# A change to a kernel

A Trainium2 kernel in raw Bass. Each change is traced through the code before it is run; then its result is given, and at the end why.

## The inputs

From the reference program:

~~~python
D_MODEL = 2048
BATCH = 1
SEQ = 256
DEPTH = 1
N_MEM = 256
MEM_HEADS = 4
MEM_HD = 256
BRANCH_WIDTH = 1024
MEM_WIDTH = MEM_HEADS * MEM_HD
HG_HEADS = 8
HG_DK = 128
HG_DV = 128
HG_WIDTH = HG_HEADS * HG_DK
HG_CHUNK = 64
MLA_HEADS = 8
MLA_Q_RANK = 512
MLA_KV_RANK = 512
MLA_NOPE = 128
MLA_ROPE = 64
MLA_V = 128
MLA_QK = MLA_NOPE + MLA_ROPE
MLA_WIDTH = MLA_HEADS * MLA_V
ROPE_THETA = 10000.0
Q_BLOCK = 128
N_BRANCH = 3
D_FF = -(-8 * D_MODEL // (3 * 256)) * 256
ALPHA = (2.0 * DEPTH) ** 0.25
BETA = (8.0 * DEPTH) ** -0.25
LN_EPS = 1e-5
RMS_EPS = 1e-6
IN_SPLITS = (HG_WIDTH, HG_WIDTH, HG_WIDTH, HG_WIDTH, HG_WIDTH,
             MLA_Q_RANK, MLA_KV_RANK, MLA_ROPE, MEM_WIDTH, N_BRANCH * D_MODEL)
IN_WIDTH = sum(IN_SPLITS)
kernel_name = "hybrid_hgrn2_mla_memory_deepnorm_encoder"
_drawn_inputs = setup_inputs
def setup_inputs(seed: int = 0) -> dict:
    key = jax.random.key(seed)
    ks = jax.random.split(key, 24)
    f32 = jnp.float32
    L = DEPTH
    def nrm(k, shape, scale):
        return jax.random.normal(k, shape, f32) * scale
    def gain(k, shape):
        return 1.0 + 0.02 * jax.random.normal(k, shape, f32)
    return {
        "x": nrm(ks[0], (BATCH, SEQ, D_MODEL), 1.0),
        "mem": nrm(ks[1], (BATCH, N_MEM, D_MODEL), 1.0),
        "positions": jnp.tile(jnp.arange(SEQ, dtype=jnp.int32)[None, :], (BATCH, 1)),
        "ln_emb_g": gain(ks[2], (D_MODEL,)),
        "ln_emb_b": nrm(ks[3], (D_MODEL,), 0.02),
        "hgrn_lb_logits": nrm(ks[4], (2, DEPTH + 1, HG_WIDTH), 0.5),
        "w_in": nrm(ks[5], (L, D_MODEL, IN_WIDTH), D_MODEL ** -0.5),
        "hgrn_norm_g": gain(ks[6], (L, HG_DV)),
        "mla_g_cq": gain(ks[7], (L, MLA_Q_RANK)),
        "mla_g_ckv": gain(ks[8], (L, MLA_KV_RANK)),
        "mla_w_uq": nrm(ks[9], (L, MLA_Q_RANK, MLA_HEADS * MLA_QK), MLA_Q_RANK ** -0.5),
        "mla_w_ukv": nrm(ks[10], (L, MLA_KV_RANK, MLA_HEADS * (MLA_NOPE + MLA_V)), MLA_KV_RANK ** -0.5),
        "mem_w_kv": nrm(ks[11], (L, D_MODEL, 2 * MEM_WIDTH), D_MODEL ** -0.5),
        "w_branch": nrm(ks[12], (L, N_BRANCH, BRANCH_WIDTH, D_MODEL), BETA * BRANCH_WIDTH ** -0.5),
        "w_o": nrm(ks[13], (L, D_MODEL, D_MODEL), BETA * D_MODEL ** -0.5),
        "ln1_g": gain(ks[14], (L, D_MODEL)),
        "ln1_b": nrm(ks[15], (L, D_MODEL), 0.02),
        "w_ffn_gate": nrm(ks[16], (L, D_MODEL, D_FF), D_MODEL ** -0.5),
        "w_ffn_up": nrm(ks[17], (L, D_MODEL, D_FF), D_MODEL ** -0.5),
        "w_ffn_down": nrm(ks[18], (L, D_FF, D_MODEL), BETA * D_FF ** -0.5),
        "ln2_g": gain(ks[19], (L, D_MODEL)),
        "ln2_b": nrm(ks[20], (L, D_MODEL), 0.02),
    }
def setup_inputs(seed=0):
    import zlib
    import numpy as np
    out = dict(_drawn_inputs(seed))
    spreads = {}
    factors = {'mem': 3.369,
     'ln_emb_b': 2.709,
     'hgrn_lb_logits': 8.0,
     'hgrn_norm_g': 177.424,
     'mla_g_cq': 8.0,
     'mla_g_ckv': 8.0,
     'mla_w_uq': 3.732,
     'mla_w_ukv': 3.011,
     'mem_w_kv': 3.171,
     'ln1_g': 2.673,
     'ln2_g': 24.731,
     'ln2_b': 24.382,
     'ln1_b': 6.073}
    for name, (base, spread) in spreads.items():
        noise = np.random.default_rng([zlib.crc32(name.encode()), seed]).standard_normal(out[name].shape)
        drawn = base * np.exp(spread * noise) if base else spread * noise
        out[name] = __import__('jax').numpy.asarray(drawn.astype(out[name].dtype))
    for name, factor in factors.items():
        out[name] = (out[name] * factor).astype(out[name].dtype)
    return out
~~~

## The kernel

This version passes the check below. Parts that the changes do not touch are left out, as marked.

~~~python
from contextlib import ExitStack
import numpy as np
import concourse.bass as bass
from concourse import mybir
F32 = mybir.dt.float32
F32R = mybir.dt.float32r
I32 = mybir.dt.int32
ALU = mybir.AluOpType
ACT = mybir.ActivationFunctionType
P = 128
D = 2048
T = 256
TT = T // P
KD = D // P
# ... lines 15 to 19 left out
NOPE, ROPE, VD = 128, 64, 128
HALF = ROPE // 2
MEM_HEADS, MEM_HD = 4, 256
DFF = 5632
KF = DFF // P
PIECE = 2048
FF_COLUMNS = DFF // 512
SQ = 32
QUADS = P // SQ
# ... lines 29 to 37 left out
PHASES = [("mem_k", 8), ("mem_v", 8), ("c_q", 4), ("c_kv", 4), ("f_fw", 8), ("f_bw", 8), ("q_hg", 8), ("i_hg", 8),
          ("uq_nope", 2), ("uq_rope", 1), ("uk", 2), ("uv", 2), ("k_rope", 1), ("q_mem", 8), ("g_hg", 8),
          ("gates", 48), ("branch", 24), ("w_o", 16), ("ffn", 88), ("down", 44)]
FIRST = {}
PIECES = 0
for _name, _count in PHASES:
# ... lines 44 to 50 stand in the diff
for _name, _count in PHASES:
    GROUP[_name] = _g
    _g += GROUPS[_name]
TWO_BY_256 = ("c_q", "c_kv", "gates", "branch", "ffn")
SPLIT = ("mem_k", "f_fw", "f_bw", "q_hg", "q_mem", "g_hg")
LOW = {}
for _name in SPLIT:
    for _k in range(GROUPS[_name]):
# ... lines 59 to 65 stand in the diff
EARLY_PARTS = [(n, HALF_PIECE * h) for n in range(EARLY) for h in range(2)]
MEM_PARTS = [slice(4 * c, 4 * c + 4) for c in range(4)]
# ... lines 68 to 70 left out
STATS_SLOT, NORM_SLOT = 6, 8
CONST_SLOT = 16
FOUR_BLOCKS = [FIRST["uq_nope"], FIRST["uq_nope"] + 1, FIRST["uq_rope"], FIRST["uk"], FIRST["uk"] + 1]
# ... lines 74 to 79 left out
class Nth:
    def __init__(self, c, i=None, step=0):
        self.c, self.i, self.step = c, i, step
    def __add__(self, k):
        return Nth(self.c + k, self.i, self.step)
    def at(self, m):
        assert self.step % m == 0
        return self.c % m
    def over(self, m):
        assert self.step % m == 0
        return self.c // m if self.i is None else self.i * (self.step // m) + self.c // m
    def value(self):
        return self.over(1)
def hg_count(pair, step):
    return 11 * pair + (step if step < 10 else 10)
def encoder_program(nc, stream, mem_t, x, pos, ln_rows, lb_logits, hg_gain, c_gains, inv_freq, identity, level_masks,
                    head_mask, out):
    scratch = nc.dram_tensor("scratch", (UNITS, P, 512), F32, kind="Internal").ap()
    h_scratch = nc.dram_tensor("h_scratch", (T, D), F32, kind="Internal").ap()
    turned_scratch = nc.dram_tensor("turned_scratch", (2, TT * QUADS, P, P), F32, kind="Internal").ap()
    merged_scratch = nc.dram_tensor("merged_scratch", (4, TT * QUADS, P, P), F32, kind="Internal").ap()
# ... lines 101 to 103 left out
    def at(name, kb, shape, dt=F32):
        return nc.alloc_sbuf_tensor_at(name, [P] + shape, dt, offset=base + int(kb * KB))
    raw = at("raw", 0, [4, PIECE])
    weight_lo = at("weight_lo", 0, [4, PIECE], F32R)
    weight_hi = at("weight_hi", 32, [4, PIECE], F32R)
    act_both = at("act_both", 64, [KD, 2, T], F32R)
    act_hi, act_lo = act_both[:, :, 0, :], act_both[:, :, 1, :]
# ... lines 111 to 147 left out
    k_rope = at("k_rope", 180, [2, T])
# ... lines 149 to 171 left out
    product = at("product", 128, [TT, 512])
    merged_blocks = at("merged_blocks", 136, [TT * QUADS, P])
# ... lines 174 to 185 stand in the diff
    lb = small[:, 32:48].rearrange("p (d h) -> p d h", d=2)
# ... lines 187 to 200 left out
    with ExitStack() as ctx:
        pair = [ctx.enter_context(nc.psum_tensor(f"pair{i}", [P, 2, 512], F32)) for i in range(2)]
        side = [ctx.enter_context(nc.psum_tensor(f"side{i}", [P, 512], F32)) for i in range(4)]
        def sem(name):
            return ctx.enter_context(nc.semaphore(name))
# ... lines 206 to 211 left out
        piece_used = sem("piece_used")
        pair_free = [sem(f"pair_free{i}") for i in range(2)]
# ... lines 214 to 229 left out
        h_done = sem("h_done")
# ... lines 231 to 233 left out
        turned_l = sem("turned_l")
# ... lines 235 to 284 left out
        m_in = sem("m_in")
# ... lines 286 to 292 stand in the diff
        z_in = [sem(f"z_in{i}") for i in range(4)]
        rows1_in = sem("rows1_in")
        rows2_in = sem("rows2_in")
        ff_h = sem("ff_h")
        ff_l = sem("ff_l")
# ... lines 298 to 309 left out
        def raw_of(n):
            return (extra_raw if extra(n) else raw)[:, n.at(4), :]
# ... lines 312 to 315 left out
        def landed(n):
            if extra(n):
                return extra_in[n.at(4)], 16
            return raw_full[n.at(4)], (Nth(n.c // 4, n.i, n.step // 4).value() + (0 if past_extra(n) else 1) - (1 if n.at(4) < EARLY else 0)) * 16
        def past_extra(n):
# ... lines 321 to 326 stand in the diff
            g = g if isinstance(g, Nth) else Nth(g)
            eng.wait_ge(pair_free[g.at(2)], g.over(2) + 1)
# ... lines 329 to 332 left out
        def _(sp):
            def phase(name, pattern, **sizes):
                return stream[FIRST[name]:FIRST[name] + dict(PHASES)[name]].rearrange(pattern, **sizes)
# ... lines 336 to 367 left out
            def loads(a, b):
                rounds = (b - a) // 4
                if rounds > 1 and (b <= FIRST["c_q"] or FIRST["f_fw"] <= a and b <= FIRST["gates"]):
                    with sp.Fori(0, rounds) as i:
                        for j in range(4):
                            load(Nth(a + j, i, 4))
                    a += 4 * rounds
                for n in range(a, b):
                    load(Nth(n))
# ... lines 377 to 490 left out
            for j in (15, 11):
                load(Nth(first + j))
# ... lines 493 to 524 stand in the diff
                    sp.wait_ge(out_rows, 4 * t + j + 1)
                    sp.dma_start(out[t * P:(t + 1) * P, part], z[:, t, part]).then_inc(out_done, 16)
            sp.wait_ge(out_done, 16 * 4 * TT)
        @block.gpsimd
        def _(pool):
            pool.memset(ones[:], 1.0).then_inc(ones_set, 1)
            def hg_pack_k(p, s):
                k = hg_count(p, s)
                dst = k_hat[:, k % 2]
# ... lines 534 to 545 left out
                if s == 0:
                    pool.tensor_tensor(dst, pre_c[:], pre_d[:], ALU.add).then_inc(hg_packed_k, 1)
                    return
                w = 1 << (s - 1)
                for hand, src in ((0, pre_c), (1, pre_d)):
                    last = pool.tensor_copy(
                        dst.rearrange("p h (b e c) -> p (h b) e c", e=2, c=w)[:, :, hand, :],
                        src[:].rearrange("p h (b e c) -> p (h b) e c", e=2, c=w)[:, :, hand, :])
                last.then_inc(hg_packed_k, 1)
            for n in range(HG_SLOT, HG_END + 1):
# ... lines 556 to 561 stand in the diff
            def chain(ins):
                steps[0] += 1
                ins.then_inc(act_step, 1)
                act.wait_ge(act_step, steps[0])
            def split_hi(n):
                act.wait_ge(*landed(n))
                act.activation(hi_of(n), raw_of(n), ACT.Copy).then_inc(extra_h if extra(n) else h_ready, 1)
            def ended(n):
                act.wait_ge(piece_used, n.value() if isinstance(n, Nth) else n)
# ... lines 571 to 617 left out
            def load_table(func):
                act.activation(spare, hgain, func)
# ... lines 620 to 803 left out
            load_table(ACT.Silu)
# ... lines 805 to 829 stand in the diff
        @block.vector
        def _(dve):
            steps = [0]
            def chain(ins):
                steps[0] += 1
                ins.then_inc(dve_step, 1)
                dve.wait_ge(dve_step, steps[0])
            def split_lo(n):
                if extra(n):
                    dve.wait_ge(extra_h, n.c - FIRST["w_o"] - 11)
                else:
                    dve.wait_ge(h_ready, nth_split(n))
                dve.tensor_tensor(lo_of(n), raw_of(n), hi_of(n).bitcast(F32), ALU.subtract)\
                   .then_inc(extra_l if extra(n) else l_ready, 1)
# ... lines 844 to 878 left out
            def squares(blocks, t, rows, done):
                dst = blocks.rearrange("p (m t) (b k) -> p t k m b", t=TT, k=4)[:, t]
                ins = dve.transpose(dst, rows.rearrange("p (k m b) -> p k m b", k=4, m=QUADS))
                if t == TT - 1:
                    ins.then_inc(done, 1)
# ... lines 884 to 1168 left out
            def last_residual(g, k):
                t = k % 2
                zc = z[:, t, 3 * 512:4 * 512]
                ins = dve.scalar_tensor_tensor(out=zc, in0=zc, scalar=ALPHA, in1=pair[g % 2][:, t, :], op0=ALU.mult,
# ... lines 1173 to 1201 left out
            dve.wait_ge(piece_used, n + 16)
# ... lines 1203 to 1208 left out
            norm_part(1, 2, z, ln1_rows, h_done)
            lo_of_turned(5, 8)
            norm_part(1, 3, z, ln1_rows, h_done)
# ... lines 1212 to 1250 stand in the diff
                zc = z[:, 1, c * 512:(c + 1) * 512]
                dve.tensor_tensor(zc, zc, ln2_rows[:, 0, c * 512:(c + 1) * 512], ALU.mult).then_inc(z_gained, 1)
            dve.wait_ge(tile_summed, 2)
            last_residual(g0 + 3, 4)
# ... lines 1255 to 1261 stand in the diff
            chain(dve.scalar_tensor_tensor(out=v, in0=v, scalar=mv[:, 1, 0:1], in1=ln2_rows[:, 0, 3 * 512:4 * 512],
                                           op0=ALU.subtract, op1=ALU.mult))
            invert_root(5)
            for c in LAST_ORDER[1]:
# ... lines 1266 to 1268 left out
                dve.scalar_tensor_tensor(out=z[:, 1, part], in0=side[c][:] if c < 3 else v, scalar=rstd[:, 1:2],
                                         in1=ln2_rows[:, 1, part], op0=ALU.mult, op1=ALU.add).then_inc(out_rows, 1)
        @block.tensor
        def _(pe):
            def begin(n):
                if extra(n):
                    pe.wait_ge(extra_l, n.c - FIRST["w_o"] - 11)
                else:
                    pe.wait_ge(l_ready, nth_split(n))
            def begin_group(g):
                g = g if isinstance(g, Nth) else Nth(g)
                if g.c >= 2:
                    wait_taken(pe, g + -2)
# ... lines 1282 to 1313 left out
            def features_by_three(n, out, width, column, kts, k0, hi, lo, first, last):
                w_hi = hi_of(n).rearrange("p (k c) -> p k c", c=width)
                w_lo = lo_of(n).rearrange("p (k c) -> p k c", c=width)
                for k in range(kts):
                    f = slice(column, column + P)
                    a = k0 + k
                    pe.matmul(out, w_hi[:, k, f], hi[:, a, :], start=first and k == 0, stop=False)
                    pe.matmul(out, w_hi[:, k, f], lo[:, a, :], start=False, stop=False)
# ... lines 1322 to 1328 stand in the diff
                begin(n)
                for t in tiles:
                    out = pair[g % 2][:, t, :].rearrange("p (h c) -> p h c", h=2)
                    for k in range(4):
                        tok = slice(t * P, (t + 1) * P)
                        pe.matmul(out, hi[:, k0 + k, tok], w_hi[:, k, :], start=first and k == 0, stop=False)
                        pe.matmul(out, hi[:, k0 + k, tok], w_lo[:, k, :], start=False, stop=False)
                        mm = pe.matmul(out, lo[:, k0 + k, tok], w_hi[:, k, :], start=False, stop=last and k == 3)
# ... lines 1337 to 1344 left out
            def t_piece(n, g, quarter, quarters, hi, lo, between=None):
                if quarter == 0:
                    begin_group(g)
                g = g.at(2) if isinstance(g, Nth) else g
                first, last = quarter == 0, quarter == quarters - 1
                if between:
                    tokens(n, g, 4 * quarter, hi, lo, first, last, (0,))
                    between()
                    mm = tokens(n, g, 4 * quarter, hi, lo, first, last, (1,))
                else:
                    mm = tokens(n, g, 4 * quarter, hi, lo, first, last)
                mm.then_inc(piece_used, 1)
            def tile_by_tile(n, g, count, quarters, hi, lo, between=None):
# ... lines 1358 to 1364 stand in the diff
                                between(q)
                    if t == 0:
                        mm.then_inc(tile_summed, 1)
            def four_blocks(n, g, hi, lo, k0):
                begin(n)
                for b in range(4):
# ... lines 1371 to 1373 left out
                    if b == 1:
                        mm.then_inc(two_blocks, 1)
                mm.then_inc(piece_used, 1)
# ... lines 1377 to 1535 left out
            tile_by_tile(FIRST["w_o"] + 16, GROUP["w_o"] + 3, 4, 4, act_hi, act_lo, turn_first_tile)
# ... lines 1537 to 1539 left out
            for t in range(TT):
                for q in range(4):
                    pe.wait_ge(turned_l, 8 + 4 * t + q + 1)
                    mm = tokens(Nth(n + q), g % 2, 4 * q, act_hi, act_lo, q == 0, q == 3, (t,))
                    if t == 1:
                        mm.then_inc(piece_used, 1)
                    if (t, q) in turn_after:
# ... lines 1547 to 1560 stand in the diff
            pe.wait_ge(mean_spread, 1)
            for c in range(3):
                pe.matmul(side[c][:], mean_diag[:], ln2_rows[:, 0, c * 512:(c + 1) * 512], start=False, stop=True)\
                  .then_inc(centred, 1)
def _pieces(inputs):
    w_in, w_uq, w_ukv = inputs["w_in"][0], inputs["mla_w_uq"][0], inputs["mla_w_ukv"][0]
    w_mem, w_branch, w_o = inputs["mem_w_kv"][0], inputs["w_branch"][0], inputs["w_o"][0]
    w_gate, w_up, w_down = inputs["w_ffn_gate"][0], inputs["w_ffn_up"][0], inputs["w_ffn_down"][0]
    at, begin = 0, {}
# ... lines 1570 to 1581 left out
    def tokens(w, c0, width, quarters=4):
        for c in range(c0, c0 + width, 512):
            for q in range(quarters):
                yield cut(w, 4 * q, 4, slice(c, c + 512))
# ... lines 1586 to 1603 left out
    yield cut(w_in, 0, KD, np.tile(begin["k_rope"] + np.arange(ROPE), 2))
# ... lines 1605 to 1621 left out
    stream = np.empty((PIECES, P, PIECE), np.float32)
    n = 0
    for n, piece in enumerate(_pieces(inputs)):
        stream[n] = piece
# ... lines 1626 to 1654 left out
~~~

## The check

Each version is built for the chip and then run in the instruction-level simulator with its race detector on. The run must end, and the outputs must be finite and agree with the reference within bounds. A version can fail by a data race, a semaphore race, a deadlock, NaN or inf, wrong values, a read of memory that it has not written, or a refusal by the build. The simulator fills memory that was never written with NaN and refuses most reads of bytes that still belong to an earlier tile.

## Change 1, to the kernel above

~~~diff
--- before.py
+++ after.py
@@ -44,7 +44,7 @@
     FIRST[_name] = PIECES
     PIECES += _count
 GROUPS = {"mem_k": 4, "mem_v": 2, "q_mem": 4, "g_hg": 4, "f_fw": 4, "f_bw": 4, "q_hg": 4, "i_hg": 2, "c_q": 1, "c_kv": 1,
-          "uq_nope": 4, "uq_rope": 2, "uk": 4, "uv": 2, "k_rope": 1, "gates": 12, "branch": 12, "w_o": 4, "ffn": 22,
+          "uq_nope": 4, "uq_rope": 2, "uk": 4, "uv": 2, "k_rope": 1, "gates": 12, "branch": 12, "w_o": 4, "ffn": 2,
           "down": 4}
 GROUP = {}
 _g = 0
@@ -59,7 +59,14 @@
         LOW[GROUP[_name] + _k] = len(LOW)
 U_KM, U_VM, U_QM, U_G, U_GATES = 0, 4, 8, 12, 16
 LOOK = 2
-FF_SLOT = 5
+BLOCKS, PLAIN, PRODUCTS, TAKEN = 5, 8, 14, 6
+RING_FFN = 8
+DOWN = FIRST["ffn"] + RING_FFN
+SKIPPED = FIRST["down"] - DOWN
+END = PIECES - SKIPPED
+W_A, W_D, W_B, W_E, W_F, W_H, W_G0, W_G1 = range(8)
+WEIGHT = (W_A, W_D, W_B, W_E, W_F, W_H, W_A, W_D, W_B, W_E, W_F, W_G0, W_G1, W_H)
+F_A5, F_S2, F_N4, F_S3 = range(4)
 EARLY = 3
 HALF_PIECE = PIECE // 2
 LAST_ORDER = ((0, 1, 2, 3), (3, 0, 1, 2))
@@ -174,12 +181,20 @@
     merged_land = at("merged_land", 140, [2, 4 * T])
     z = at("z", 196, [TT, D])
     ln1_rows = at("ln1_rows", 104, [2, D])
-    ff_hi = at("ff_hi", 104, [KF, T], F32R)
-    ff_lo = at("ff_lo", 148, [KF, T], F32R)
-    ff_land = at("ff_land", 96.5, [4 * T])
-    ff_blocks = at("ff_blocks", 192, [TT * QUADS, P])
-    silu = at("silu", 212, [TT, 512])
-    ff = at("ff", 216, [TT, 512])
+    ff_both = at("ff_both", 104, [FF_COLUMNS, 2, 4, T], F32R)
+    ff_blocks = at("ff_blocks", 216, [TT * QUADS, P])
+    ff_land = [at(f"ff_land{i}", kb, [4 * T]) for i, kb in enumerate((136, 140, 192, 208, 212))]
+    silu = at("silu", 208, [2, TT, 512])
+    sums = at("sums", 96.5, [3, 512])
+    sum_more = at("sum_more", 220, [512])
+    second = at("second", 56, [PIECE])
+    part_raw = at("part_raw", 104, [6, PIECE])
+    part_lo = at("part_lo", 104, [6, PIECE], F32R)
+    part_hi = at("part_hi", 152, [3, PIECE], F32R)
+    act_sum = at("act_sum", 136, [KD, T])
+    form_raw = at("form_raw", 176, [4, 8, P])
+    form_lo = at("form_lo", 176, [4, 8, P], F32R)
+    form_hi = at("form_hi", 192, [4, 8, P], F32R)
     def cols(a, b):
         return small[:, a:b]
     lbl = small[:, 0:32].rearrange("p (d l h) -> p d l h", d=2, l=2)
@@ -286,7 +301,26 @@
         ff_made = sem("ff_made")
         ff_turned = sem("ff_turned")
         ff_out = sem("ff_out")
-        ff_in = sem("ff_in")
+        ff_in = [sem(f"ff_in{i}") for i in range(5)]
+        part_in = [sem(f"part_in{i}") for i in range(8)]
+        part_sum = sem("part_sum")
+        third_sum = sem("third_sum")
+        part_h = sem("part_h")
+        part_l = sem("part_l")
+        part_used = sem("part_used")
+        bank_read = sem("bank_read")
+        first_copied = sem("first_copied")
+        plain_in = [sem(f"plain_in{i}") for i in range(3)]
+        plain_h = sem("plain_h")
+        plain_l = sem("plain_l")
+        plain_used = sem("plain_used")
+        gate_taken = sem("gate_taken")
+        act_summed = sem("act_summed")
+        form_made = sem("form_made")
+        form_h = sem("form_h")
+        form_l = sem("form_l")
+        z_out = sem("z_out")
+        z_back = sem("z_back")
         merged_sum = sem("merged_sum")
         merged_h = sem("merged_h")
         merged_l = sem("merged_l")
@@ -321,6 +355,29 @@
             return n.c >= FIRST["ffn"]
         def nth_split(n):
             return (n + (1 - EARLY - (EXTRA if past_extra(n) else 0))).value()
+        def part_of(w):
+            return part_raw[:, w, :] if w < W_G0 else raw[:, 3, :] if w == W_G0 else second[:]
+        def part_lo_of(w):
+            return part_lo[:, w, :] if w < W_G0 else weight_lo[:, 3, :] if w == W_G0 else weight_hi[:, 3, :]
+        def part_ready(eng, p, j):
+            w, s = WEIGHT[j], j // 6 if j < 12 else 1
+            first = 3 * (2 * p + s)
+            if w == W_D:
+                eng.wait_ge(part_sum, first + 1)
+            elif w == W_F:
+                eng.wait_ge(part_sum, first + 2)
+            elif w == W_B:
+                eng.wait_ge(third_sum, 16 * (2 * p + s + 1))
+            elif w == W_H:
+                eng.wait_ge(part_sum, first + 3)
+            else:
+                eng.wait_ge(part_in[w], 16 * ((p if w >= W_G0 else 2 * p + s) + 1))
+        def plain_slot(m):
+            return (m + 2) % 3
+        def s_pair(t):
+            return pair[GROUP["ffn"] % 2][:, t, :]
+        def plain_pair():
+            return pair[(GROUP["ffn"] + 1) % 2]
         def unit_at(n, later):
             return ATTN_SLOTS.index(n - later) if n - later in ATTN_SLOTS else None
         def wait_taken(eng, g):
@@ -493,32 +550,122 @@
             for r in range(2):
                 gain_and_bias(ln1_rows, 2, r, rows1_in)
                 load(Nth(FIRST["ffn"] + r))
-            loads(FIRST["ffn"] + 2, FIRST["ffn"] + 8)
+            loads(FIRST["ffn"] + 2, FIRST["ffn"] + 4)
+            def ffn_part(column, m, q):
+                half = 4 * 256
+                src = phase("ffn", "(c h m f) p e -> m f c p h e", h=2, m=2, f=2)[m, q // 2][column]
+                return src[:, :, q % 2 * half:(q % 2 + 1) * half]
+            def load_part(p, s, w):
+                c0 = 2 * p + 1
+                column, q = {W_A: (c0, s), W_B: (c0 + 1, s), W_E: (c0 + 1, 2 + s), W_G0: (c0, 2), W_G1: (c0, 3)}[w]
+                sp.dma_start(part_of(w).rearrange("p (h c) -> p h c", h=2), ffn_part(column, 1, q)).then_inc(part_in[w], 16)
+            def load_plain(p, j):
+                m = PLAIN * p + j
+                if m >= 3:
+                    sp.wait_ge(plain_used, m - 2)
+                sp.dma_start(raw[:, plain_slot(m), :].rearrange("p (h c) -> p h c", h=2),
+                             ffn_part(2 * p + 1 + j // 4, 0, j % 4)).then_inc(plain_in[plain_slot(m)], 16)
+            def load_down(m):
+                n = Nth(DOWN + m)
+                if m >= 4:
+                    sp.wait_ge(piece_used, n.c - 3)
+                sp.dma_start(raw_of(n), stream[FIRST["down"] + m]).then_inc(landed(n)[0], 16)
             def save_ff(c):
                 sp.wait_ge(ff_turned, c + 1)
                 sp.dma_start(ff_scratch[c].rearrange("m p e -> p m e"), ff_blocks[:]).then_inc(ff_out, 16)
             def fetch_ff(c):
+                i = c if c < 2 else 2 + (c - 2) % 3
                 sp.wait_ge(ff_out, 16 * (c + 1))
-                if c:
-                    sp.wait_ge(ff_l, c)
+                if c >= 5:
+                    sp.wait_ge(ff_l, c - 2)
                 for m in range(QUADS):
                     src = ff_scratch[c, TT * m:TT * m + TT].rearrange("t (i a) e -> a (t i) e", i=QUADS)
-                    dst = ff_land[SQ * m:SQ * m + SQ].rearrange("p (s e) -> p s e", e=P)
-                    sp.dma_start(dst, src).then_inc(ff_in, 16)
-            for c in range(1, 11):
-                for j in range(8):
-                    load(Nth(FIRST["ffn"] + 8 * c + j))
-                    if j == 4:
-                        save_ff(c - 1)
-                    if j == 5:
-                        fetch_ff(c - 1)
-            loads(FIRST["down"], FIRST["down"] + 4)
-            sp.wait_ge(piece_used, FIRST["down"])
+                    dst = ff_land[i][SQ * m:SQ * m + SQ].rearrange("p (s e) -> p s e", e=P)
+                    sp.dma_start(dst, src).then_inc(ff_in[i], 16)
+            first = FIRST["ffn"]
+            sp.wait_ge(piece_used, first)
+            load_part(0, 0, W_B)
+            load_part(0, 0, W_E)
+            loads(first + 4, first + 6)
+            sp.wait_ge(h_done, 16)
+            load_part(0, 0, W_A)
+            loads(first + 6, first + 8)
+            for t in range(TT):
+                sp.dma_start(h_scratch[t * P:(t + 1) * P, :], z[:, t, :]).then_inc(z_out, 16)
+            sp.wait_ge(piece_used, first + 5)
+            load_plain(0, 1)
+            sp.wait_ge(piece_used, first + 6)
+            load_plain(0, 2)
+            sp.wait_ge(piece_used, first + 7)
+            load_plain(0, 0)
+            sp.wait_ge(piece_used, first + 8)
+            load_part(0, 0, W_G0)
+            load_part(0, 1, W_G1)
+            for p in range(BLOCKS):
+                done = PRODUCTS * p
+                sp.wait_ge(part_used, done + 1)
+                load_part(p, 1, W_A)
+                save_ff(2 * p - 1 if p else 0)
+                load_plain(p, 3)
+                sp.wait_ge(part_used, done + 3)
+                load_part(p, 1, W_B)
+                if p:
+                    save_ff(2 * p)
+                load_plain(p, 4)
+                sp.wait_ge(part_used, done + 4)
+                load_part(p, 1, W_E)
+                load_plain(p, 5)
+                load_plain(p, 6)
+                if p == BLOCKS - 1:
+                    break
+                sp.wait_ge(part_used, done + 7)
+                load_part(p + 1, 0, W_A)
+                load_plain(p, 7)
+                sp.wait_ge(part_used, done + 9)
+                load_part(p + 1, 0, W_B)
+                sp.wait_ge(part_used, done + 10)
+                load_part(p + 1, 0, W_E)
+                load_plain(p + 1, 0)
+                sp.wait_ge(part_used, done + 12)
+                load_part(p + 1, 0, W_G0)
+                load_plain(p + 1, 1)
+                sp.wait_ge(part_used, done + 13)
+                load_part(p + 1, 1, W_G1)
+                load_plain(p + 1, 2)
+            load_plain(BLOCKS - 1, 7)
+            done = PRODUCTS * (BLOCKS - 1)
+            sp.wait_ge(plain_used, PLAIN * BLOCKS - 2)
+            load_down(0)
+            sp.wait_ge(part_used, done + 11)
+            fetch_ff(0)
+            fetch_ff(1)
+            sp.wait_ge(plain_used, PLAIN * BLOCKS - 1)
+            load_down(1)
+            sp.wait_ge(part_used, done + 13)
+            load_down(3)
+            sp.wait_ge(part_used, done + 14)
+            fetch_ff(2)
+            sp.wait_ge(plain_used, PLAIN * BLOCKS)
+            load_down(2)
+            save_ff(9)
+            fetch_ff(3)
+            sp.wait_ge(z_out, 32)
+            for t in range(TT):
+                sp.dma_start(z[:, t, :], h_scratch[t * P:(t + 1) * P, :]).then_inc(z_back, 16)
+            save_ff(10)
+            load_down(4)
+            sp.wait_ge(ff_turned, 11)
+            fetch_ff(4)
+            load_down(5)
+            fetch_ff(5)
+            for m in range(6, 11):
+                load_down(m)
+                fetch_ff(m)
             for r in range(2):
                 gain_and_bias(ln2_rows, 4, r, rows2_in)
-                load(Nth(FIRST["down"] + 4 + r))
-                (save_ff, fetch_ff)[r](10)
-            loads(FIRST["down"] + 6, PIECES)
+                load_down(11 + r)
+            for m in range(13, 44):
+                load_down(m)
             for t in range(TT):
                 for j, c in enumerate(LAST_ORDER[t]):
                     part = slice(c * 512, (c + 1) * 512)
@@ -556,6 +703,14 @@
                 now = hg_at(n, 0)
                 if now:
                     hg_pack_k(*now)
+            half = 4 * 256
+            up = stream[FIRST["ffn"]:FIRST["ffn"] + dict(PHASES)["ffn"]]\
+                .rearrange("(c h m f) p e -> m f c p h e", h=2, m=2, f=2)[1, 1]
+            for p in range(BLOCKS):
+                for s in range(2):
+                    pool.wait_ge(part_sum, 3 * (2 * p + s) + 1)
+                    pool.dma_start(part_of(W_B).rearrange("p (h c) -> p h c", h=2),
+                                   up[2 * p + 2][:, :, s * half:(s + 1) * half], accum_op=ALU.add).then_inc(third_sum, 16)
         @block.scalar
         def _(act):
             steps = [0]
@@ -805,25 +960,91 @@
             for b in (4, 5, 6, 7):
                 turned_part(b, 8)
             def round_ff(c):
-                act.wait_ge(ff_in, 16 * QUADS * (c + 1))
-                act.activation(ff_hi[:, 4 * c:4 * c + 4, :], ff_land[:].rearrange("p (t k) -> p k t", k=4), ACT.Copy).then_inc(ff_h, 1)
-            for c in range(11):
-                n, g = FIRST["ffn"] + 8 * c, GROUP["ffn"] + 2 * c
-                if c:
-                    load_table(ACT.Silu)
-                for j in range(0 if c else 1, 8):
-                    split_hi(Nth(n + 1 + LOOK + j))
-                    if j == 3:
-                        ended(n + 4)
-                        wait_taken(act, g - 1)
-                        act.activation(silu[:], pair[g % 2][:], ACT.Silu).then_inc(pair_free[g % 2], 1)
-                    if j == FF_SLOT and c:
-                        round_ff(c - 1)
-            n = FIRST["down"]
-            for m in range(n + 1 + LOOK, PIECES):
-                split_hi(Nth(m))
-                if m == n + 1 + LOOK + FF_SLOT:
-                    round_ff(10)
+                i = c if c < 2 else 2 + (c - 2) % 3
+                act.wait_ge(ff_in[i], 16 * QUADS * (1 if c < 2 else (c - 2) // 3 + 1))
+                if c < 6:
+                    act.wait_ge(part_used, PRODUCTS * (BLOCKS - 1) + (7, 8, 9, 10, 14, 14)[c])
+                if c == 4:
+                    act.wait_ge(ff_l, 2)
+                act.activation(ff_both[:, c, 0], ff_land[i][:].rearrange("p (t k) -> p k t", k=4), ACT.Copy)\
+                   .then_inc(ff_h, 1)
+            def part_split(p, j):
+                k = PRODUCTS * p + j
+                if k >= 3:
+                    act.wait_ge(part_used, k - 2)
+                part_ready(act, p, j)
+                act.activation(part_hi[:, k % 3, :], part_of(WEIGHT[j]), ACT.Copy).then_inc(part_h, 1)
+            def plain_split(p, j):
+                m = PLAIN * p + j
+                act.wait_ge(plain_in[plain_slot(m)], 16 * (m // 3 + 1))
+                act.activation(weight_hi[:, plain_slot(m), :], raw[:, plain_slot(m), :], ACT.Copy).then_inc(plain_h, 1)
+            def take_gate(p, k):
+                act.wait_ge(plain_used, PLAIN * p + 4 * k + 4)
+                if 2 * p + k:
+                    act.wait_ge(ff_turned, 2 * p + k)
+                act.activation(silu[:, k], plain_pair()[:], ACT.Silu).then_inc(gate_taken, 1)
+            def copy_first(p):
+                act.wait_ge(part_used, PRODUCTS * p + 7)
+                if p:
+                    act.wait_ge(ff_made, 4 * p - 3)
+                act.activation(sums[:, 0, :], side[0][:], ACT.Copy).then_inc(first_copied, 1)
+            def round_form(f):
+                act.wait_ge(form_made, f + 1)
+                if f == 1:
+                    act.wait_ge(z_out, 32)
+                act.activation(form_hi[:, f], form_raw[:, f], ACT.Copy).then_inc(form_h, 1)
+            n, g = FIRST["ffn"], GROUP["ffn"]
+            split_hi(Nth(n + 4))
+            split_hi(Nth(n + 5))
+            round_form(F_A5)
+            ended(n + 4)
+            wait_taken(act, g - 1)
+            act.activation(silu[:, 1], pair[g % 2][:], ACT.Silu).then_inc(pair_free[g % 2], 1)
+            split_hi(Nth(n + 6))
+            round_form(F_S2)
+            round_form(F_N4)
+            round_form(F_S3)
+            split_hi(Nth(n + 7))
+            for p in range(BLOCKS):
+                part_split(p, 0)
+                part_split(p, 1)
+                plain_split(p, 0)
+                if p:
+                    take_gate(p - 1, 1)
+                part_split(p, 2)
+                plain_split(p, 1)
+                part_split(p, 3)
+                part_split(p, 4)
+                plain_split(p, 2)
+                part_split(p, 5)
+                plain_split(p, 3)
+                part_split(p, 6)
+                part_split(p, 7)
+                plain_split(p, 4)
+                part_split(p, 8)
+                take_gate(p, 0)
+                part_split(p, 9)
+                plain_split(p, 5)
+                copy_first(p)
+                part_split(p, 10)
+                part_split(p, 11)
+                plain_split(p, 6)
+                part_split(p, 12)
+                part_split(p, 13)
+                plain_split(p, 7)
+            split_hi(Nth(DOWN))
+            round_ff(0)
+            split_hi(Nth(DOWN + 1))
+            round_ff(1)
+            take_gate(BLOCKS - 1, 1)
+            round_ff(2)
+            split_hi(Nth(DOWN + 2))
+            split_hi(Nth(DOWN + 3))
+            round_ff(3)
+            for m in range(4, 44):
+                split_hi(Nth(DOWN + m))
+                if m < FF_COLUMNS:
+                    round_ff(m)
             load_table(ACT.Sqrt)
             for k in (4, 5):
                 root(k)
@@ -1212,39 +1433,170 @@
             lo_of_turned(6, 8)
             lo_of_turned(7, 8)
             def lo_of_ff(c):
+                i = c if c < 2 else 2 + (c - 2) % 3
                 dve.wait_ge(ff_h, c + 1)
-                dve.tensor_tensor(ff_lo[:, 4 * c:4 * c + 4, :], ff_land[:].rearrange("p (t k) -> p k t", k=4),
-                                  ff_hi[:, 4 * c:4 * c + 4, :].bitcast(F32), ALU.subtract).then_inc(ff_l, 1)
+                dve.tensor_tensor(ff_both[:, c, 1], ff_land[i][:].rearrange("p (t k) -> p k t", k=4),
+                                  ff_both[:, c, 0].bitcast(F32), ALU.subtract).then_inc(ff_l, 1)
             def turn_ff(c):
-                dve.wait_ge(ff_made, c + 1)
                 if c:
+                    dve.wait_ge(ff_made, 2 * c)
                     dve.wait_ge(ff_out, 16 * c)
                 for t in range(TT):
-                    squares(ff_blocks[:], t, ff[:, t, :], ff_turned)
-            for c in range(11):
-                n, g = FIRST["ffn"] + 8 * c, GROUP["ffn"] + 2 * c
-                for j in range(0 if c else 1, 8):
-                    split_lo(Nth(n + 1 + LOOK + j))
-                    if j == 0:
-                        turn_ff(c - 1)
-                    if j == FF_SLOT and c:
-                        lo_of_ff(c - 1)
-                dve.wait_ge(piece_used, n + 8)
-                wait_taken(dve, g)
-                dve.tensor_tensor(ff[:], pair[(g + 1) % 2][:], silu[:], ALU.mult).then_inc(ff_made, 1)
-                dve.wait_ge(ff_made, c + 1)
-                dve.sem_inc(pair_free[(g + 1) % 2], 1)
-            n = FIRST["down"]
+                    squares(ff_blocks[:], t, silu[:, (c + 1) % 2, t, :], ff_turned)
+            def part_split(p, j):
+                dve.wait_ge(part_h, PRODUCTS * p + j + 1)
+                w = WEIGHT[j]
+                dve.tensor_tensor(part_lo_of(w), part_of(w), part_hi[:, (PRODUCTS * p + j) % 3, :].bitcast(F32),
+                                  ALU.subtract).then_inc(part_l, 1)
+            def plain_split(p, j):
+                m = PLAIN * p + j
+                dve.wait_ge(plain_h, m + 1)
+                dve.tensor_tensor(weight_lo[:, plain_slot(m), :], raw[:, plain_slot(m), :],
+                                  weight_hi[:, plain_slot(m), :].bitcast(F32), ALU.subtract).then_inc(plain_l, 1)
+            def used(p, s, first, second):
+                if 2 * p + s:
+                    dve.wait_ge(part_used, PRODUCTS * p + first if s else PRODUCTS * (p - 1) + second)
+            def sum_t1(p, s):
+                dve.wait_ge(part_in[W_A], 16 * (2 * p + s + 1))
+                dve.wait_ge(part_in[W_B], 16 * (2 * p + s + 1))
+                used(p, s, 2, 8)
+                dve.tensor_tensor(part_of(W_D), part_of(W_A), part_of(W_B), ALU.add).then_inc(part_sum, 1)
+            def sum_t2(p, s):
+                dve.wait_ge(part_in[W_E], 16 * (2 * p + s + 1))
+                dve.wait_ge(part_sum, 3 * (2 * p + s) + 1)
+                used(p, s, 5, 11)
+                dve.tensor_tensor(part_of(W_F), part_of(W_D), part_of(W_E), ALU.add).then_inc(part_sum, 1)
+            def sum_t4(p, s):
+                w = (W_G0, W_G1)[s]
+                dve.wait_ge(part_in[w], 16 * (p + 1))
+                dve.wait_ge(part_sum, 3 * (2 * p + s) + 2)
+                used(p, s, 6, 14)
+                dve.tensor_tensor(part_of(W_H), part_of(W_F), part_of(w), ALU.add).then_inc(part_sum, 1)
+            def take_sums(p):
+                first, x1, x2, x3 = sums[:, 0, :], sums[:, 1, :], sums[:, 2, :], sum_more[:]
+                dve.wait_ge(first_copied, p + 1)
+                dve.wait_ge(part_used, PRODUCTS * p + 11)
+                dve.tensor_tensor(x3, first, s_pair(0), ALU.add).then_inc(bank_read, 1)
+                dve.wait_ge(bank_read, TAKEN * p + 1)
+                dve.tensor_tensor(x1, x3, side[2][:], ALU.add).then_inc(bank_read, 1)
+                dve.wait_ge(bank_read, TAKEN * p + 2)
+                chain(dve.tensor_tensor(x2, side[1][:], x1, ALU.subtract))
+                dve.tensor_tensor(x3, side[1][:], x3, ALU.subtract).then_inc(bank_read, 1)
+                dve.wait_ge(bank_read, TAKEN * p + 3)
+                dve.tensor_tensor(x3, x3, side[3][:], ALU.add).then_inc(bank_read, 1)
+            def gate_first(p):
+                x0 = sums[:, 0, :]
+                dve.wait_ge(part_used, PRODUCTS * p + 13)
+                dve.tensor_tensor(x0, x0, side[0][:], ALU.add).then_inc(bank_read, 1)
+                dve.wait_ge(gate_taken, 2 * p + 1)
+                dve.wait_ge(bank_read, TAKEN * p + 5)
+                dve.tensor_tensor(silu[:, 0, 0, :], x0, silu[:, 0, 0, :], ALU.mult).then_inc(ff_made, 1)
+            def gate_second(p):
+                x1 = sums[:, 1, :]
+                dve.wait_ge(part_used, PRODUCTS * p + 14)
+                dve.tensor_tensor(x1, x1, s_pair(1), ALU.add).then_inc(bank_read, 1)
+                dve.wait_ge(bank_read, TAKEN * p + 6)
+                dve.tensor_tensor(silu[:, 0, 1, :], x1, silu[:, 0, 1, :], ALU.mult).then_inc(ff_made, 1)
+            def gate_others(p):
+                dve.wait_ge(gate_taken, 2 * p + 2)
+                dve.wait_ge(bank_read, TAKEN * p + 4)
+                dve.tensor_tensor(silu[:, 1, 0, :], sum_more[:], silu[:, 1, 0, :], ALU.mult).then_inc(ff_made, 1)
+                dve.tensor_tensor(silu[:, 1, 1, :], sums[:, 2, :], silu[:, 1, 1, :], ALU.mult).then_inc(ff_made, 1)
+            def lo_of_form(f):
+                dve.wait_ge(form_h, f + 1)
+                dve.tensor_tensor(form_lo[:, f], form_raw[:, f], form_hi[:, f].bitcast(F32), ALU.subtract).then_inc(form_l, 1)
+            n, g = FIRST["ffn"], GROUP["ffn"]
+            a11, a12 = act_sum[:, 0:8, 0:P], act_sum[:, 8:16, 0:P]
+            a21, a22 = act_sum[:, 0:8, P:T], act_sum[:, 8:16, P:T]
+            split_lo(Nth(n + 4))
+            dve.wait_ge(turned_l, 16)
+            dve.tensor_tensor(act_sum[:], act_hi.bitcast(F32), act_lo.bitcast(F32), ALU.add).then_inc(act_summed, 1)
+            split_lo(Nth(n + 5))
+            dve.wait_ge(act_summed, 1)
+            dve.tensor_tensor(form_raw[:, F_A5], a21, a22, ALU.subtract).then_inc(form_made, 1)
+            dve.wait_ge(form_made, 1)
+            dve.tensor_tensor(form_raw[:, F_S2], form_raw[:, F_A5], a11, ALU.subtract).then_inc(form_made, 1)
+            dve.wait_ge(form_made, 2)
+            dve.tensor_tensor(form_raw[:, F_N4], form_raw[:, F_S2], a12, ALU.add).then_inc(form_made, 1)
+            dve.tensor_tensor(form_raw[:, F_S3], a11, a21, ALU.subtract).then_inc(form_made, 1)
+            split_lo(Nth(n + 6))
+            lo_of_form(F_A5)
+            sum_t1(0, 0)
+            split_lo(Nth(n + 7))
+            part_split(0, 0)
+            lo_of_form(F_S3)
+            sum_t2(0, 0)
+            part_split(0, 1)
+            for p in range(BLOCKS):
+                if p:
+                    sum_t1(p, 0)
+                    part_split(p, 0)
+                    gate_first(p - 1)
+                    sum_t2(p, 0)
+                    part_split(p, 1)
+                    gate_second(p - 1)
+                plain_split(p, 0)
+                if p:
+                    turn_ff(2 * p - 1)
+                else:
+                    dve.wait_ge(piece_used, n + 8)
+                    wait_taken(dve, g)
+                    dve.tensor_tensor(silu[:, 1], plain_pair()[:], silu[:, 1], ALU.mult).then_inc(pair_free[(g + 1) % 2], 1)
+                    wait_taken(dve, g + 1)
+                    turn_ff(0)
+                    lo_of_form(F_N4)
+                    lo_of_form(F_S2)
+                sum_t4(p, 0)
+                if p:
+                    gate_others(p - 1)
+                part_split(p, 2)
+                plain_split(p, 1)
+                if p:
+                    turn_ff(2 * p)
+                part_split(p, 3)
+                part_split(p, 4)
+                plain_split(p, 2)
+                part_split(p, 5)
+                plain_split(p, 3)
+                sum_t1(p, 1)
+                part_split(p, 6)
+                sum_t2(p, 1)
+                part_split(p, 7)
+                plain_split(p, 4)
+                sum_t4(p, 1)
+                part_split(p, 8)
+                part_split(p, 9)
+                plain_split(p, 5)
+                part_split(p, 10)
+                part_split(p, 11)
+                plain_split(p, 6)
+                part_split(p, 12)
+                part_split(p, 13)
+                plain_split(p, 7)
+                take_sums(p)
+            p = BLOCKS - 1
+            split_lo(Nth(DOWN))
+            lo_of_ff(0)
+            gate_first(p)
+            gate_second(p)
+            split_lo(Nth(DOWN + 1))
+            lo_of_ff(1)
+            turn_ff(9)
+            gate_others(p)
+            lo_of_ff(2)
+            split_lo(Nth(DOWN + 2))
+            turn_ff(10)
+            split_lo(Nth(DOWN + 3))
+            lo_of_ff(3)
             g0 = GROUP["down"]
-            for m in range(n + 1, PIECES - LOOK):
-                split_lo(Nth(m + LOOK))
-                if m == n + 1:
-                    turn_ff(10)
-                if m == n + 1 + FF_SLOT:
-                    lo_of_ff(10)
-                if (m - n) % 11 == 0:
-                    c = (m - n) // 11 - 1
-                    dve.wait_ge(piece_used, m)
+            for m in range(4, 44):
+                split_lo(Nth(DOWN + m))
+                if m < FF_COLUMNS:
+                    lo_of_ff(m)
+                if m in (13, 24, 35):
+                    c = (m - 2) // 11 - 1
+                    dve.wait_ge(z_back, 32)
+                    dve.wait_ge(piece_used, DOWN + 11 * (c + 1))
                     residual(g0 + c, c)
             dve.wait_ge(rows2_in, 32)
             for c in range(3):
@@ -1255,7 +1607,7 @@
             invert_root(4)
             for c in LAST_ORDER[0]:
                 norm_part(0, c, z, ln2_rows, out_rows)
-            dve.wait_ge(piece_used, PIECES)
+            dve.wait_ge(piece_used, END)
             last_residual(g0 + 3, 5)
             dve.tensor_scalar(mean_diag[:], ident[:], mv[:, 1, 0:1], -1.0, ALU.mult, ALU.mult).then_inc(mean_spread, 1)
             v = z[:, 1, 3 * 512:4 * 512]
@@ -1322,7 +1674,7 @@
                     mm = pe.matmul(out, w_lo[:, k, f], hi[:, a, :], start=False, stop=last and k == kts - 1)
                 return mm
             def tokens(n, g, k0, hi, lo, first, last, tiles=(0, 1)):
-                two = any(0 <= n.c - FIRST[name] < dict(PHASES)[name] for name in TWO_BY_256)
+                two = n.c < DOWN and any(0 <= n.c - FIRST[name] < dict(PHASES)[name] for name in TWO_BY_256)
                 columns = "p (h k c) -> p k h c" if two else "p (k h c) -> p k h c"
                 w_hi = hi_of(n).rearrange(columns, h=2, c=256)
                 w_lo = lo_of(n).rearrange(columns, h=2, c=256)
@@ -1358,7 +1710,9 @@
                 for t in range(TT):
                     for q in range(quarters - count, quarters):
                         m = n - quarters + q
-                        mm = tokens(Nth(m), g, 4 * q, hi, lo, q == 0, q == quarters - 1, (t,))
+                        by_group = hi is None
+                        mm = tokens(Nth(m), g, 0 if by_group else 4 * q, ff_both[:, q, 0] if by_group else hi,
+                                    ff_both[:, q, 1] if by_group else lo, q == 0, q == quarters - 1, (t,))
                         if t == 1:
                             mm.then_inc(piece_used, 1)
                             if between:
@@ -1547,14 +1901,101 @@
                         turn(turn_after[t, q], z, 8, h_done)
             for j in range(4, 8):
                 t_piece(Nth(n + j), g + j // 4, j % 4, 4, act_hi, act_lo)
-            with pe.Fori(1, 11) as i:
-                for j in range(8):
-                    t_piece(Nth(n + j, i, 8), Nth(g + j // 4, i, 2), j % 4, 4, act_hi, act_lo)
-            for j in range(41):
-                if j < 11:
-                    pe.wait_ge(ff_l, j + 1)
-                t_piece(Nth(FIRST["down"] + j), GROUP["down"] + j // 11, j % 11, 11, ff_hi, ff_lo)
-            tile_by_tile(PIECES, GROUP["down"] + 3, 3, 11, ff_hi, ff_lo)
+            def product(p, j, out, hi, lo):
+                s = 0 if j < 6 or j == 11 else 1
+                pe.wait_ge(part_l, PRODUCTS * p + j + 1)
+                w_hi = part_hi[:, (PRODUCTS * p + j) % 3, :].rearrange("p (h k c) -> p k h c", h=2, c=256)
+                w_lo = part_lo_of(WEIGHT[j]).rearrange("p (h k c) -> p k h c", h=2, c=256)
+                out = out.rearrange("p (h c) -> p h c", h=2)
+                for k in range(4):
+                    a = 4 * s + k
+                    pe.matmul(out, hi[:, a, :], w_hi[:, k], start=(j < 6 or j == 11) and k == 0, stop=False)
+                    pe.matmul(out, hi[:, a, :], w_lo[:, k], start=False, stop=False)
+                    mm = pe.matmul(out, lo[:, a, :], w_hi[:, k], start=False, stop=j >= 6 and j != 11 and k == 3)
+                mm.then_inc(part_used, 1)
+            def plain(p, j):
+                m, q = PLAIN * p + j, j % 4
+                if q == 0:
+                    if m:
+                        pe.wait_ge(gate_taken, m // 4)
+                    else:
+                        wait_taken(pe, GROUP["ffn"] + 1)
+                pe.wait_ge(plain_l, m + 1)
+                w_hi = weight_hi[:, plain_slot(m), :].rearrange("p (h k c) -> p k h c", h=2, c=256)
+                w_lo = weight_lo[:, plain_slot(m), :].rearrange("p (h k c) -> p k h c", h=2, c=256)
+                for t in range(TT):
+                    out, tok = plain_pair()[:, t, :].rearrange("p (h c) -> p h c", h=2), slice(t * P, (t + 1) * P)
+                    for k in range(4):
+                        a = 4 * q + k
+                        pe.matmul(out, act_hi[:, a, tok], w_hi[:, k], start=q == 0 and k == 0, stop=False)
+                        pe.matmul(out, act_hi[:, a, tok], w_lo[:, k], start=False, stop=False)
+                        mm = pe.matmul(out, act_lo[:, a, tok], w_hi[:, k], start=False, stop=q == 3 and k == 3)
+                mm.then_inc(plain_used, 1)
+            a11 = act_hi[:, 0:8, 0:P], act_lo[:, 0:8, 0:P]
+            a12 = act_hi[:, 8:16, 0:P], act_lo[:, 8:16, 0:P]
+            a22 = act_hi[:, 8:16, P:T], act_lo[:, 8:16, P:T]
+            a5, s2, n4, s3 = ((form_hi[:, f], form_lo[:, f]) for f in (F_A5, F_S2, F_N4, F_S3))
+            bank1, bank5, bank7, bank3 = (side[i][:] for i in range(4))
+            bank6, bank4 = s_pair(0), s_pair(1)
+            for p in range(BLOCKS):
+                if p:
+                    pe.wait_ge(bank_read, TAKEN * (p - 1) + 5)
+                product(p, 0, bank1, *a11)
+                if p:
+                    pe.wait_ge(bank_read, TAKEN * (p - 1) + 3)
+                else:
+                    pe.wait_ge(form_l, 1)
+                product(p, 1, bank5, *a5)
+                plain(p, 0)
+                if p:
+                    pe.wait_ge(bank_read, TAKEN * (p - 1) + 2)
+                else:
+                    pe.wait_ge(form_l, 2)
+                product(p, 2, bank7, *s3)
+                plain(p, 1)
+                if p:
+                    pe.wait_ge(bank_read, TAKEN * (p - 1) + 4)
+                else:
+                    pe.wait_ge(form_l, 3)
+                product(p, 3, bank3, *n4)
+                if p:
+                    pe.wait_ge(bank_read, TAKEN * (p - 1) + 1)
+                else:
+                    pe.wait_ge(form_l, 4)
+                    wait_taken(pe, GROUP["ffn"])
+                product(p, 4, bank6, *s2)
+                plain(p, 2)
+                if p:
+                    pe.wait_ge(bank_read, TAKEN * (p - 1) + 6)
+                product(p, 5, bank4, *a22)
+                plain(p, 3)
+                product(p, 6, bank1, *a11)
+                product(p, 7, bank5, *a5)
+                plain(p, 4)
+                product(p, 8, bank7, *s3)
+                product(p, 9, bank3, *n4)
+                plain(p, 5)
+                product(p, 10, bank6, *s2)
+                pe.wait_ge(first_copied, p + 1)
+                product(p, 11, bank1, *a12)
+                plain(p, 6)
+                product(p, 12, bank1, *a12)
+                product(p, 13, bank4, *a22)
+                plain(p, 7)
+            g = GROUP["down"]
+            for m in range(41):
+                c, q = m // 11, m % 11
+                if q == 0:
+                    begin_group(g + c)
+                if m == 0:
+                    pe.wait_ge(bank_read, TAKEN * BLOCKS)
+                if m == 11:
+                    pe.wait_ge(gate_taken, 2 * BLOCKS)
+                if m < FF_COLUMNS:
+                    pe.wait_ge(ff_l, m + 1)
+                tokens(Nth(DOWN + m), g + c, 0, ff_both[:, q, 0], ff_both[:, q, 1], q == 0, q == 10)\
+                    .then_inc(piece_used, 1)
+            tile_by_tile(END, GROUP["down"] + 3, 3, 11, None, None)
             for c in range(3):
                 pe.wait_ge(z_gained, c + 1)
                 pe.matmul(side[c][:], ident[:], z[:, 1, c * 512:(c + 1) * 512], start=True, stop=False)
~~~

### Trace

1. The diff by hunk.
 - `GROUPS["ffn"]` goes 22 to 2. New constants include `DOWN = FIRST["ffn"] + 8`, `END`, `WEIGHT` and the form numbers.
 - SBUF map: `ff_both`, `ff_blocks`, five `ff_land`, `silu`, `sums`, `sum_more`, `second`, `part_*`, `act_sum`, `form_*`.
 - Semaphores: `ff_in` becomes five; `part_*`, `plain_*`, `bank_read`, `gate_taken`, `z_out`, `z_back` and others are added.
 - Helpers: `part_of`, `part_ready`, `plain_slot`, `s_pair`, `plain_pair`.
 - SP: part and plain loads, `save_ff`/`fetch_ff`, z stored to `h_scratch` and fetched back, down loads.
 - Pool: accumulating DMAs into `W_B`.
 - ACT, DVE: splits, sums, gates, forms, down splits, residual waits.
 - PE: `tokens` and `tile_by_tile` operands, 14 products and 8 plain pieces per block, the down loop.

2. Map in KB. `ff_both` is 11*2*4*256*4 = 90112 B, 104..192, 8 per column. `part_raw` 104..152 (A, D, B, E, F, H), `part_hi` 152..176, `form_raw` 176..192, `form_hi` 192..208 at 4 per form, `act_sum` 136..152. `silu` is 8 KB, 208..216; `ff_blocks` 216..220; `sum_more` 220..222; `sums` 96.5..102.5. The unchanged `z = at("z", 196, [TT, D])` is 2*2048*4 = 16384 B, 196..212, so z row tile 1 is 204..212. Each `ff_land` is 4 KB: 136..140, 140..144, 192..196, 208..212, 212..216. What sits beside 220 is in omitted lines.

3. Do the forms trample live z? `round_form` waits `z_out` 32 when f == 1, and form 1 begins at 196; form 0 is 192..196, outside z. The first write of `silu[:, 0]` (208..212) is `take_gate(0, 0)`, later on ACT. Closed by `act.wait_ge(z_out, 32)`.

4. Can `sum_t2` write F (136..144) over `act_sum` while forms read it? All four form subtractions precede `sum_t1` on DVE, and `sum_t2` waits for the `part_sum` increment that `sum_t1` posts after them. PE never reads `act_sum`. The sums H and F themselves wait on `part_used` through `used`: s=1 of p=0 waits 2, 5, 6, which cover j=1 (D), j=4 (F), j=5 (H). For p=1, s=0 they are 8, 11, 14, which cover j=7, 10, 13. Right.

5. `W_B` receives a plain DMA, then an accumulating one from Pool. Is the read-modify-write ordered? Pool waits `part_sum` 3*(2p+s)+1, posted by `sum_t1`, which itself waited `part_in[W_B]`; so the load has landed and its plain value has been consumed. `part_ready` for B waits `third_sum` 16*(2p+s+1). SP reloads B after `part_used` done+3, where j=2 was the B product. The Trainium skill permits accumulation on GpSimd's DMA and asks for such waits.

6. Split slots: `part_hi` slot k%3 waits `part_used` k-2, so k=3 waits 1, freeing slot 0. Plain slot (m+2)%3: m=0,1,2 take 2,0,1, and SP waits piece_used first+8, +5, +6 or later; m=3 waits `plain_used` 1. Counts agree at m=39, `plain_used` 37. The reload overwrites `raw` only after PE has consumed both halves.

7. PSUM: do banks collide? Bank1 is side[0]: j=0, 6, then `first_copied`, then j=11, 12. `copy_first` reads after `part_used` 7 and PE waits `first_copied` p+1 before j=11. The five reads in `take_sums` and `gate_first` post `bank_read` 1..5, and `gate_second` posts 6; block p+1 waits 5, 3, 2, 4, 1, 6 for banks 1, 5, 7, 3, 6, 4. Bank5 is read twice, in `x2` (chained) and the third `bank_read`, so 3 covers both. Bank4 is s_pair(1), read by the sixth. Every bank has its wait.

8. Columns: `turn_ff(1)` waits `ff_made` 2 and reads `silu[:, 0]`; `turn_ff(2)` waits 4 and reads `silu[:, 1]`. `turn_ff(0)` has no `ff_made`, but `wait_taken(dve, g + 1)` waits for the multiply's own increment. `take_gate` waits `ff_turned` 2p+k before refilling. This holds at k=0, p=4: `ff_turned` 8, posted by `turn_ff(7)`, which read `silu[:, 0]` last.

9. Down landings. c=0 and 1 use 136 and 140, released by `part_used` done+11 (F last used at j=10). c=2 uses 192, form A5's high half, released by done+14. For c≥2 the index is 2+(c-2)%3: c=3 gives 3, c=4 gives 4, c=5 gives 2, c=6 gives 3, c=9 gives 3. Reuse at c=5 waits `ff_l` 3; at c=6, `ff_l` 4. ACT at c=4 writes `ff_both` column 4 (136..144) after `ff_l` 2. All fine between landings.

10. Does landing 3 share bytes with anything else then live? It is 208..212. SP runs, in order:
 `save_ff(9)`, `fetch_ff(3)`, `sp.wait_ge(z_out, 32)`, then `sp.dma_start(z[:, t, :], h_scratch[...])` for t = 0, 1.
 `save_ff(9)` waits `ff_turned` 10, so `silu[:, 0]` is free. `fetch_ff(3)` then starts four DMAs into 208..212, and the t=1 copy writes 204..212. The upper 4 KB coincide. `z_out` 32 was posted by the stores long ago and says nothing about `ff_in[3]`. The Trainium skill's DMA page says two DMAs, even from one queue, are not ordered without a completion wait; SP waits on no `ff_in`.

11. Could another wait close it? SP's next statement that involves landing 3's consumers is `ff_l` 3 at `fetch_ff(5)`, after the z copies were issued. ACT's `round_ff(3)` waits `ff_in[3]` 64 and reads 208..212 with no wait on `z_back`; DVE's `lo_of_ff(3)` also reads it. DVE waits `z_back` only at m=13. So the reload also races those reads.

12. Even a lucky order loses data: `fetch_ff(6)` and `fetch_ff(9)` write 208..212 again, before `residual` reads z at m=13. z row tile 1, columns 1024..2047, would hold ff values, giving wrong output for tokens 128..255. By contrast landing 2 (192..196) and landing 4 (212..216, after `ff_turned` 11) lie outside z.

13. Remaining places. The down loop waits `bank_read` 30 at m=0 and `gate_taken` 10 at m=11; `ff_l` to 11. `load_down(3)` follows `part_used` done+13, the last use of weight_lo slot 3 and G0 (j=11) and G1 (j=12). No cyclic wait shows: SP's `ff_turned` 10 and 11 depend on DVE's `turn_ff(9)`, `turn_ff(10)`; the latter needs `ff_out` 160 from `save_ff(9)`, issued earlier, and `lo_of_ff(2)` before it needs `fetch_ff(2)`, also issued earlier.

14. Weighing: the two unordered writes at 208..212 exist on every schedule, since no wait separates them, and the run reaches them before outputs can be compared. Wrong values would follow too on a chip, but in the check the race detector meets the overlap first. The forecast is a data race between `fetch_ff(3)` and the reload of z.

Verdict before the run: it fails with a data race (chance of passing: 4 in 100).

### Result

The version failed with a data race.

~~~text
RaceCondition: Single-core race (core 0)
WRITE(z_116) without proper synchronization with prior op WRITE(ff_land3_123) that updates ff_in3 to 16, but this WRITE only waited on ff_in3 >= 0. Both are SDMA packets (numbered per (queue, engine) ring, over the whole run, in the order their producers registered them): prior is packets on HWDGE queue of SP (qSPDynamicHW) engines 0,1,2,3,4,5,6,7,8,9,10,11,12,13,14,15 (#355 on engine 0); current is packets on HWDGE queue of SP (qSPDynamicHW) engines 0,1,2,3,4,5,6,7,8,9,10,11,12,13,14,15 (#360 on engine 0): the two DMAs spray these bytes over their engines differently (or the simulator does no [cut]
Prior Instruction I-801 :  SP DMACopy wait:S[ff_out]>=64 out=[dt.float32@ff_land3_123_set:[[1024, 32], [128, 8], [1, 128]]] in=[dt.float32@ff_scratch_set+393216:[[128, 32], [4096, 8], [1, 128]]] queue=qSPDynamicHW mode=Copy oob_is_err=True cce_op=AluOpType.bypass single_packet=False ant_dge_precooked=True  update:S[ff_in3]+=16
Current Instruction I-807 :  SP DMACopy out=[dt.float32@z_116_set+2048:[[4096, 128], [1, 2048]]] in=[dt.float32@h_scratch_set+262144:[[2048, 128], [1, 2048]]] queue=qSPDynamicHW mode=Copy oob_is_err=True cce_op=AluOpType.bypass single_packet=False ant_dge_precooked=True  update:S[z_back]+=16
~~~

## Trying a fix

Steps 10 to 12 found this fault: I-801 is one of `fetch_ff(3)`'s writes to `ff_land3` at 208..212, and I-807 reloads z row tile 1 at 204..212. The reload's `ff_in3 >= 0` is step 11's missing wait. It must also follow landings 6 and 9.

~~~diff
--- before.py
+++ after.py
@@ -650,7 +650,4 @@
             save_ff(9)
             fetch_ff(3)
-            sp.wait_ge(z_out, 32)
-            for t in range(TT):
-                sp.dma_start(z[:, t, :], h_scratch[t * P:(t + 1) * P, :]).then_inc(z_back, 16)
             save_ff(10)
             load_down(4)
@@ -662,4 +659,8 @@
                 load_down(m)
                 fetch_ff(m)
+            sp.wait_ge(z_out, 32)
+            sp.wait_ge(ff_l, 10)
+            for t in range(TT):
+                sp.dma_start(z[:, t, :], h_scratch[t * P:(t + 1) * P, :]).then_inc(z_back, 16)
             for r in range(2):
                 gain_and_bias(ln2_rows, 4, r, rows2_in)
~~~

`ff_l` 10 follows `lo_of_ff(9)`, hence the last landing at 208..212 and both its readers, so z returns to free bytes. Landing 10 lies at 212..216. No cycle appears: pieces and landings through 10 are issued before the wait, and `z_back` is needed only at m = 13. The down phase has not yet run to its end, and the left-out lines there may still hide a second fault. Chance of passing: 77 in 100.

The patched version passed the check.

The run confirms that the race is gone and that the new wait brings no deadlock; the patched version was not run on a chip. It cures the fault, but row tile 0 at 196..204 shares no landing's bytes and now waits too. The patch gives up the overlap of both reloads with landings 3 to 9. Untested alternative: landing 3 over `sums`, after `ff_made` 20.

## Why change 1 failed

The rule is the one that step 10 takes from the Trainium skill: a later DMA's write is ordered after an earlier DMA's write only through the earlier one's completion. Before the change no such pair existed: in the FFN and down phases `z` stayed at 196..212 without a reload, and the landing stood apart at 96.5..100.5.

A chip would be harmed (not run), by the refills of step 12 as well as by the race.

The trace in hindsight. The forecast was right, and by the real cause. Steps 10 and 12 decided it and hold. False details elsewhere:
- Step 4, "four form subtractions": three subtractions and one addition (`F_N4`).
- Step 6, "m=0,1,2 take 2,0,1, and SP waits piece_used first+8": `load_plain(0, 0)` follows first+7.
- Step 11, "next statement that involves landing 3's consumers is `ff_l` 3": that value covers `lo_of_ff(2)`, landing 2; landing 3 needs `ff_l` 4, at `fetch_ff(6)`.
- Step 11, "DVE waits `z_back` only at m=13": the wait stands at m = 13, 24 and 35. m = 13 is the first, and the "only at m = 13" of the try needs the same correction. Its finding of no cycle stands, since no `z_back` wait comes before m = 13.

None touches the finding. The overwrite in step 12 was not seen in a run, since the race stopped the failing one first; the patched version has neither fault.

To carry over. When a change saves a buffer to DRAM, reuses its SBUF bytes and loads it back, compare the reload's full byte range with every landing already in flight and with every later refill. Demand a completion wait, direct or through the landing's readers, for each overlap. A refill of the same bytes must also not fall between the reload and the last reader of the reloaded data, since a wait alone would not save that data.
